# A change to a kernel

A Trainium2 kernel in raw Bass. Each change is traced through the code before it is run; then its result is given, and at the end why.

## The inputs

From the reference program:

~~~python
D_MODEL = 1024
BATCH = 1
SEQ = 1024
DEPTH = 1
DEC_BATCH = 8
DEC_SEQ = 8
PAST_LEN = 256
PAGE_SIZE = 128
BRANCH_W = D_MODEL // 2
GLA_H = 4
GLA_DK = BRANCH_W // (2 * GLA_H)
GLA_DV = BRANCH_W // GLA_H
GLA_LR = 16
GLA_TAU = 16.0
GLA_CHUNK = 64
FOX_HD = 64
FOX_H = BRANCH_W // FOX_HD
FOX_QBLK = 128
CONV_D = BRANCH_W
CONV_W = 3
N_BRANCH = 3
N_EXPERTS = 16
N_GROUPS = 4
EXP_PER_GROUP = N_EXPERTS // N_GROUPS
TOP_K = 2
D_EXPERT = D_MODEL // 4
LN_EPS = 1e-5
DEEPNORM_ALPHA = (2 * DEPTH) ** 0.25
DEEPNORM_BETA = (8 * DEPTH) ** -0.25
IN_SPLITS = (
    ('gla_q', GLA_H * GLA_DK), ('gla_k', GLA_H * GLA_DK), ('gla_v', GLA_H * GLA_DV),
    ('gla_a', GLA_LR), ('gla_r', GLA_H * GLA_DV),
    ('fox_q', FOX_H * FOX_HD), ('fox_k', FOX_H * FOX_HD), ('fox_v', FOX_H * FOX_HD),
    ('fox_f', FOX_H),
    ('conv_b', CONV_D), ('conv_c', CONV_D), ('conv_h', CONV_D),
    ('gate', N_BRANCH * D_MODEL),
)
D_IN = sum(n for _, n in IN_SPLITS)
~~~

The reference program's inputs, by name, type and shape:

~~~text
x_prompt: float32 [1, 1024, 1024]
x_sample: float32 [8, 8, 1024]
cache_fox_k: float32 [1, 20, 128, 8, 64]
cache_fox_v: float32 [1, 20, 128, 8, 64]
cache_fox_logf: float32 [1, 20, 128, 8]
state_gla: float32 [1, 8, 4, 64, 128]
state_conv: float32 [1, 8, 2, 512]
page_table: int32 [8, 2]
w_in: float32 [1, 1024, 7704]
w_gla_a2: float32 [1, 16, 256]
b_gla_a: float32 [1, 256]
gla_norm_g: float32 [1, 512]
b_fox_f: float32 [1, 8]
conv_w: float32 [1, 3, 512]
w_branch: float32 [1, 3, 512, 1024]
w_out: float32 [1, 1024, 1024]
ln1_g: float32 [1, 1024]
ln1_b: float32 [1, 1024]
w_router: float32 [1024, 16]
b_router: float32 [16]
w_e_gate: float32 [1, 16, 1024, 256]
w_e_up: float32 [1, 16, 1024, 256]
w_e_down: float32 [1, 16, 256, 1024]
ln2_g: float32 [1, 1024]
ln2_b: float32 [1, 1024]
~~~

## The kernel

This version passes the check below. Parts that the changes do not touch are left out, as marked.

~~~python
from contextlib import ExitStack
import concourse.bass as bass
import numpy as np
from concourse import mybir
F32 = mybir.dt.float32
F32R = mybir.dt.float32r
I32 = mybir.dt.int32
U32 = mybir.dt.uint32
BF16 = mybir.dt.bfloat16
ALU = mybir.AluOpType
ACT = mybir.ActivationFunctionType
X = mybir.AxisListType.X
D = 1024
KC = D // 128
SEQ = 1024
DB, DT = 8, 8
TOK = SEQ + DB * DT
BW = 512
H_GLA, DK, DV = 4, 64, 128
LR = 16
H_FOX, HD = 8, 64
CHUNK = 64
PAGE = 128
NPAGE = 2
# ... lines 25 to 33 left out
BIG = 1.0e30
class Chain:
    def __init__(self, eng, sem, start=0):
        self.eng, self.sem, self.n = eng, sem, start
# ... lines 38 to 44 left out
    last = [n for n in nums if n + 1 not in nums]
# ... lines 46 to 52 left out
def f32(ap):
    return ap.bitcast(F32)
# ... lines 55 to 87 left out
def project_slab(sh, eng, n, first=0, last_unit=9):
# ... lines 89 to 179 left out
    def sb(name, shape, dt=F32):
        return ctx.enter_context(nc.sbuf_tensor("sm_" + name, shape, dt))
    def sem(name):
        return sh.front_sem("sm_" + name)
# ... lines 184 to 190 left out
    zero, loaded, head, tail, ready = (sem(n) for n in ("zero", "loaded", "head", "tail", "ready"))
    act_s, dve_s, lf_ready, lf_tr, stored, c_ready, pool_s, lf_out = (
        sem(n) for n in ("act", "dve", "lf_ready", "lf_tr", "stored", "c_ready", "pool", "lf_out"))
# ... lines 194 to 270 left out
        def sb(name, shape, dt=F32):
            return ctx.enter_context(nc.sbuf_tensor("cv_" + name, shape, dt))
        def sem(name):
            return sh.front_sem("cv_" + name)
        rows = sb("rows", [19, BW])
# ... lines 276 to 285 left out
        stored, st_ready, st_tr, st_out = sem("stored"), sem("st_ready"), sem("st_tr"), sem("st_out")
# ... lines 287 to 407 left out
def stage_gla(nc, sh):
    NCH = SEQ // CHUNK
    with ExitStack() as ctx:
        def sb(name, shape, dt=F32):
            return ctx.enter_context(nc.sbuf_tensor("gl_" + name, shape, dt))
        def sem(name):
            return sh.front_sem("gl_" + name)
# ... lines 415 to 424 left out
        S = sb("S", [128, 4, 2 * DV])
        S0 = sb("S0", [128, DB, 2 * DV])
        qz = sb("qz", [128, 9 * 64])
        decay = sb("decay", [128, NCH + DB])
# ... lines 429 to 466 left out
        POOL_DONE = 8 + 3 + 7
# ... lines 468 to 658 left out
        def _(eng):
            ch = Chain(eng, dve_s)
            for p in range(2):
# ... lines 662 to 754 left out
                for h in range(2):
# ... lines 756 to 765 left out
                    eng.tensor_tensor(T[:, 2, :].bitcast(F32R), T[:, 0, :], T[:, 1, :], ALU.subtract).then_inc(ol_ready, 1)
# ... lines 767 to 769 left out
def stage_fox(nc, sh):
    RW, RH = 2, 4
# ... lines 772 to 774 left out
    with ExitStack() as ctx:
        def sb(name, shape, dt=F32):
            return ctx.enter_context(nc.sbuf_tensor("fx_" + name, shape, dt))
        def sem(name):
            return sh.front_sem("fx_" + name)
# ... lines 780 to 787 left out
        v = sb("v", [128, 8, BW])
        P, PT = sb("P", [128, 3, SEQ]), sb("PT", [128, 2, 8, 128])
        cb = sb("cb", [128, 4, SEQ])
        o_tm = sb("o_tm", [128, 2, 2, HD])
        oh, ol = sb("oh", [128, 2, 128], F32R), sb("ol", [128, 2, 128], F32R)
        low, rsum, rinv = sb("low", [128, 4, 2]), sb("rsum", [128, 4, 2]), sb("rinv", [128, 2, 2])
        mpos, ident16 = sb("mpos", [128, 128], BF16), sb("ident16", [128, 128], BF16)
        mf = sb("mf", [128, 128])
        (pool_s, w_head, w_tail, unit_mm, unit_free, k_head, q_head, s_mm, s_out, exp_done, p_tr, pt_out, pv_done,
         dve_s, o_out, oT_tr, oT_hi, oT_lo, v_st, k_st) = (sem(n) for n in (
# ... lines 798 to 803 stand in the diff
            return 1 if Q % 8 < 4 else 2
        s_no, out_no, chunk_no, k_chunk = {}, {}, {}, {}
# ... lines 806 to 817 left out
        def last(table, Q, h=None):
# ... lines 819 to 829 left out
        def _(eng):
            def rows(p):
                if p >= 2:
                    eng.wait_ge(s_out, last(out_no, 8 * (p - 2) + 7, 1) + 1)
                for h in range(2):
                    eng.dma_start(cb[:, 2 * (p % 2) + h, :],
                                  sh.c_dram[0, 2 * p + h:2 * p + h + 1, 0:SEQ].broadcast_to([128, SEQ])).then_inc(c_in[p % 2], 16)
            def store_keys(p):
                eng.wait_ge(pt_out, k_chunk[p, 2] + 1)
# ... lines 839 to 845 left out
            ch(eng.affine_select(out=mf[:, :], in_=mf[:, :], compare_op=ALU.is_ge, fill=BIG, base=0,
                                 pattern=[[-1, 128]], channel_multiplier=1))
# ... lines 848 to 853 left out
            eng.dma_start(sh.sample_fox_v[0].rearrange("b t h d -> (b t) (h d)"), sh.vs[:, :]).then_inc(v_st, 16)
            store_keys(0)
            for Q in range(NQ):
                p, qt = divmod(Q, 8)
                eng.wait_ge(oT_lo, Q + 1)
                store_branch(sh, eng, 1, slice(128 * p, 128 * p + 128), slice(128 * qt, 128 * qt + 128),
                             oh[:, Q % 2, :], ol[:, Q % 2, :], o_st[Q % 2])
                if p < 3 and qt == 4:
                    store_keys(p + 1)
                if p < 2 and qt == 7:
                    rows(p + 2)
            for i in range(2):
                eng.wait_ge(o_st[i], 32 * (NQ // 2))
            eng.wait_ge(v_st, 32)
            eng.wait_ge(k_st, 32 * 4)
# ... lines 869 to 879 stand in the diff
                if n < kq_unit(1, 0, 0):
                    if n >= 4:
# ... lines 882 to 884 left out
            def values(half, t):
# ... lines 886 to 888 left out
                for k in range(KC):
                    for j, (x, w) in enumerate(((sh.xh, w_hi), (sh.xl, w_hi), (sh.xh, w_lo))):
                        mm = eng.matmul(out, x[:, k, 128 * t:128 * t + m], w[:, 2 * half:2 * half + 2, k, :],
                                        start=(k == 0 and j == 0), stop=(k == KC - 1 and j == 2))
                mm.then_inc(unit_mm, 1)
            def project(p, m, g, k0, k1):
# ... lines 895 to 901 left out
                for k in range(k0, k1):
                    for j, (w, x) in enumerate(((w_hi, sh.xh), (w_hi, sh.xl), (w_lo, sh.xh))):
                        mm = eng.matmul(out, w[:, b % RH, k, :], x[:, k, t0:t0 + tn],
                                        start=(k == 0 and j == 0), stop=(k == KC - 1 and j == 2), skip_group_check=True)
                if k1 == KC:
                    mm.then_inc(unit_mm, 1)
# ... lines 908 to 912 left out
            def transpose_keys(p, g):
                C = k_chunk[p, g]
                eng.wait_ge(unit_free, kq_unit(p, 0, g) + 1)
                if C >= 2:
                    eng.wait_ge(pt_out, C - 1)
                for i in range(3):
                    m = 128 if 3 * g + i < 8 else 64
                    mm = eng.transpose(sh.ps[0:m, 5 + C % 2, 128 * i:128 * i + 128],
                                       kT[:, (3 * p + g) % 2, 128 * i:128 * i + m], sh.ident[:, :])
                mm.then_inc(p_tr, 1)
# ... lines 923 to 942 left out
            def transpose_probs(Q, h):
                I = 2 * Q + h
                eng.wait_ge(exp_done, I + 1)
                for c in range(n_chunk(Q)):
                    C = chunk_no[Q, h, c]
                    if C >= 2:
                        eng.wait_ge(pt_out, C - 1)
                    for t in range(4 * c, min(4 * c + 4, Q % 8 + 1)):
                        mm = eng.transpose(sh.ps[:, 5 + C % 2, 128 * (t % 4):128 * (t % 4) + 128],
                                           P[:, I % 3, 128 * t:128 * t + 128], sh.ident[:, :])
                    mm.then_inc(p_tr, 1)
# ... lines 954 to 957 left out
            def weigh_values(Q, h):
                p, qt = divmod(Q, 8)
                if h == 0 and Q >= 1:
                    eng.wait_ge(oT_lo, Q)
                eng.wait_ge(pt_out, last(chunk_no, Q, h) + 1)
                for t in range(qt + 1):
                    mm = eng.matmul(sh.ps[:, 7, 64 * h:64 * h + 64], PT[:, h, t, :],
                                    v[:, t, 64 * (2 * p + h):64 * (2 * p + h) + 64],
                                    start=(h == 0 and t == 0), stop=(t == qt), skip_group_check=True)
                mm.then_inc(pv_done, 1)
# ... lines 968 to 994 left out
        def _(eng):
# ... lines 996 to 1007 left out
            def place_keys(p, g):
                n = kq_unit(p, 0, g)
                t0, tn = GROUPS[g]
                pn = min(tn, SEQ - t0)
                eng.wait_ge(unit_mm, n + 1)
                if p >= 2:
                    eng.wait_ge(s_mm, last(s_no, 8 * (p - 2) + 7) + 1)
                bank = sh.ps[:, unit_bank(n), :]
                eng.activation(kh[:, p % 2, t0:t0 + pn], bank[:, 0:pn], ACT.Copy)
                if g == 2:
                    eng.activation(sh.kTs[:, p, :], bank[:, pn:tn], ACT.Copy)
                i = 3 * p + g
                if i >= 2:
                    eng.wait_ge(p_tr, k_chunk[(i - 2) // 3, (i - 2) % 3] + 1)
                eng.activation(kT[:, i % 2, 0:tn], bank[:, 0:tn], ACT.Copy).then_inc(k_head, 1)
# ... lines 1023 to 1037 left out
            def store_key_tiles(p, g):
                C = k_chunk[p, g]
# ... lines 1040 to 1054 left out
            def place_probs(Q, h):
                if Q >= 1:
                    eng.wait_ge(pv_done, 2 * (Q - 1) + h + 1)
                for c in range(n_chunk(Q)):
                    C = chunk_no[Q, h, c]
                    eng.wait_ge(p_tr, C + 1)
                    nt = min(4, Q % 8 + 1 - 4 * c)
                    eng.activation(PT[:, h, 4 * c:4 * c + nt, :].rearrange("p t n -> p (t n)"),
                                   sh.ps[:, 5 + C % 2, 0:128 * nt], ACT.Copy).then_inc(pt_out, 1)
# ... lines 1064 to 1107 left out
        def _(eng):
# ... lines 1109 to 1129 left out
            def lowest(Q, h):
# ... lines 1131 to 1135 left out
                for c in range(n_chunk(Q)):
# ... lines 1137 to 1140 left out
                    eng.tensor_tensor_reduce(out=P[:, I % 3, k0:k0 + n], in0=sh.ps[:, s_bank(Q, h, c), 0:n],
                                             in1=cb[:, 2 * (p % 2) + h, k0:k0 + n], scale=1.0,
                                             scalar=low[:, I % 4, 0:1] if c else 3.0e38, op0=ALU.add, op1=ALU.min,
                                             accum_out=low[:, I % 4, c:c + 1]).then_inc(s_out, 1)
            def normalise(Q):
                ch(eng.reciprocal(rinv[:, Q % 2, :], rsum[:, Q % 4, :]))
                eng.wait_ge(pv_done, 2 * Q + 2)
                if Q >= 2:
                    eng.wait_ge(oT_tr, Q - 1)
                eng.tensor_tensor(o_tm[:, Q % 2, :, :], sh.ps[:, 7, 0:128].rearrange("p (h d) -> p h d", h=2),
                                  rinv[:, Q % 2, :].unsqueeze(2).broadcast_to([128, 2, HD]), ALU.mult).then_inc(o_out, 1)
            def out_tail(Q):
                eng.wait_ge(oT_hi, Q + 1)
                eng.tensor_tensor(ol[:, Q % 2, :], sh.ps[:, 7, 128:256], f32(oh[:, Q % 2, :]), ALU.subtract).then_inc(oT_lo, 1)
# ... lines 1155 to 1164 left out
            for Q in range(NQ):
# ... lines 1166 to 1176 left out
                if Q < 16 and Q % 8 == 5:
                    tail(8 + 2 * (Q // 8))
                eng.wait_ge(exp_done, 2 * Q + 2)
# ... lines 1180 to 1399 stand in the diff
        eng.wait_ge(sh.g_split, n)
    for c in range(2):
        col = (2 * cp + c) * 128
        eng.dma_start(raw[:, c, 0:8, :],
                      sh.w_in[0, :, bass.ds(GATE + col + j * D, 128)].rearrange("(k p) n -> p k n", p=128)
                      ).then_inc(sh.g_loaded, 16)
        eng.dma_start(raw[:, c, 8:12, :],
                      sh.w_branch[0, bass.ds(j, 1), :, col:col + 128].rearrange("o (k p) n -> p (o k) n", p=128)
                      ).then_inc(sh.g_loaded, 16)
def head_gates(sh, eng, n, s):
    raw, hi, _lo = weight_views(sh, 2, 12)
    eng.wait_ge(sh.g_loaded, 64 * (n + 1))
    eng.activation(hi[:, s % 2], raw, ACT.Copy).then_inc(sh.g_head, 1)
def tail_gates(sh, eng, n, s):
    raw, hi, lo = weight_views(sh, 2, 12)
    eng.wait_ge(sh.g_head, n + 1)
    eng.tensor_tensor(lo[:, s % 2], raw, f32(hi[:, s % 2]), ALU.subtract).then_inc(sh.g_split, 1)
def stage_gates(nc, sh):
    UJ = 24
    with ExitStack() as ctx:
        def sb(name, shape, dt=F32):
            return ctx.enter_context(nc.sbuf_tensor("gt_" + name, shape, dt))
        def sem(name):
            return sh.front_sem("gt_" + name)
        _w_raw, w_hi, w_lo = weight_views(sh, 2, 12)
        oh, ol = sb("oh", [128, 4, TOK], F32R), sb("ol", [128, 4, TOK], F32R)
# ... lines 1426 to 1437 left out
        def _(eng):
            def branch(j, last):
                eng.wait_ge(m_done, UJ * j + 1)
                for dst, src in ((oh, sh.oT_hi), (ol, sh.oT_lo)):
                    eng.dma_start(f32(dst[:, :, :]), src[bass.ds(j, 1)].rearrange("o (k p) n -> p (o k) n", p=128)
# ... lines 1443 to 1448 stand in the diff
        @block.tensor
        def _(eng):
            def branch(j):
                eng.wait_ge(m_done, UJ * j + 1)
                for s in range(4):
                    eng.wait_ge(split, 4 * j + s + 1)
                    for c in range(2):
                        for kind, bank0, ks, hi, lo, done in (("gate", 0, range(8), sh.xh, sh.xl, gate_mm),
                                                              ("branch", 4, range(4), oh, ol, br_mm)):
# ... lines 1458 to 1474 left out
        def _(eng):
            def branch(j, last):
                for s in range(4):
# ... lines 1478 to 1480 left out
                        eng.wait_ge(gate_mm, UJ * j + v + 1)
                        eng.activation(sg[:, v % 4, 0:tn], sh.ps[:, v % 4, 0:tn], ACT.Sigmoid).then_inc(sg_ready, 1)
# ... lines 1483 to 1488 stand in the diff
        @block.vector
        def _(eng):
            eng.wait_ge(m_clear, 1)
            def branch(j, last):
                for s in range(4):
                    for u in range(6):
# ... lines 1495 to 1501 left out
                        eng.wait_ge(mul_done, UJ * j + v + 1)
                        eng.tensor_tensor(sh.m[:, fb, t0:t0 + tn], sh.m[:, fb, t0:t0 + tn], sg[:, v % 4, 0:tn],
# ... lines 1504 to 1509 stand in the diff
def tile_rows(t):
    return (128 * t, 0) if t < 8 else (TOK - 128, 64)
def stage_out(nc, sh):
    with ExitStack() as ctx:
        def sb(name, shape, dt=F32):
            return ctx.enter_context(nc.sbuf_tensor("wo_" + name, shape, dt))
        def sem(name):
            return sh.front_sem("wo_" + name)
# ... lines 1518 to 1534 left out
        stored = [sh.dma_sem(f"wo_stored{i}") for i in range(3)]
        block = ctx.enter_context(nc.Block())
        @block.sync
        def _(eng):
            for k in range(KC):
                if k >= 2:
                    eng.wait_ge(w_tail, k - 1)
                eng.dma_start(w_raw[:, k % 2, :], sh.w_out[0, 128 * k:128 * k + 128, :]).then_inc(w_in[k % 2], 16)
                if k == 1:
                    for dst, src in ((gb, sh.ln1_g), (bb, sh.ln1_b)):
                        eng.dma_start(dst[:, :], src.broadcast_to([128, D])).then_inc(c_in, 16)
# ... lines 1546 to 1680 left out
    def sb(name, shape, dt=F32):
        return ctx.enter_context(nc.sbuf_tensor("rt_" + name, shape, dt))
    def sem(name):
        return ctx.enter_context(nc.semaphore("rt_" + name))
# ... lines 1685 to 1691 left out
    cnt, nt, incl, off, one16 = (sb(n, [128, NE]) for n in ("cnt", "nt", "incl", "off", "one16"))
    tot = sb("tot", [128, NT, NE])
    before_, ones = sb("before", [128, 128]), sb("ones", [128, 128])
# ... lines 1695 to 1706 left out
    (pool_s, dve_s, act_s, exp_in, oh_ready, r_mm, slots_ready, slots_mm) = (sem(n) for n in (
        "pool", "dve", "act", "exp_in", "oh_ready", "r_mm", "slots_ready", "slots_mm"))
    POOL_DONE = 11
# ... lines 1710 to 1831 left out
        def sb(name, shape, dt=F32):
            return ctx.enter_context(nc.sbuf_tensor("mo_" + name, shape, dt))
        def sem(name):
            return ctx.enter_context(nc.semaphore("mo_" + name))
# ... lines 1836 to 1846 left out
        mo.eid, mo.after = sb("eid", [1, NTILE], I32), sb("after", [1, NE], I32)
# ... lines 1848 to 2098 left out
def stage_combine(nc, sh):
    with ExitStack() as ctx:
        def sb(name, shape, dt=F32):
            return ctx.enter_context(nc.sbuf_tensor("co_" + name, shape, dt))
        def sem(name):
            return ctx.enter_context(nc.semaphore("co_" + name))
        RB = 5
# ... lines 2106 to 2109 left out
        (c_in, dve_s, var_ready, std_ready, rstd_ready, n_ready, g_ready, o_ready, r_ready) = (sem(n) for n in (
            "c_in", "dve", "var_ready", "std_ready", "rstd_ready", "n_ready", "g_ready", "o_ready", "r_ready"))
        t_in = [sem(f"t_in{i}") for i in range(RB)]
        x_in = [sem(f"x_in{i}") for i in range(RB)]
        stored = [sem(f"stored{i}") for i in range(RB)]
# ... lines 2115 to 2197 left out
def build(nc, ins, outs, upto=99):
    sh = Shared()
    sh.x_prompt = ins["x_prompt"]
    sh.x_sample = ins["x_sample"]
    sh.cache_fox_k = ins["cache_fox_k"]
    sh.cache_fox_v = ins["cache_fox_v"]
    sh.cache_fox_logf = ins["cache_fox_logf"]
    sh.state_gla = ins["state_gla"]
    sh.state_conv = ins["state_conv"]
    sh.page_table = ins["page_table"]
    sh.w_in = ins["w_in"]
    sh.w_gla_a2 = ins["w_gla_a2"]
    sh.b_gla_a = ins["b_gla_a"]
    sh.gla_norm_g = ins["gla_norm_g"]
    sh.b_fox_f = ins["b_fox_f"]
    sh.conv_w = ins["conv_w"]
    sh.w_branch = ins["w_branch"]
    sh.w_out = ins["w_out"]
    sh.ln1_g = ins["ln1_g"]
    sh.ln1_b = ins["ln1_b"]
    sh.w_router = ins["w_router"]
    sh.b_router = ins["b_router"]
    sh.w_e_gate = ins["w_e_gate"]
    sh.w_e_up = ins["w_e_up"]
    sh.w_e_down = ins["w_e_down"]
    sh.ln2_g = ins["ln2_g"]
    sh.ln2_b = ins["ln2_b"]
    sh.y_prompt = outs["y_prompt"]
    sh.y_sample = outs["y_sample"]
    sh.prompt_fox_k = outs["prompt_fox_k"]
    sh.prompt_fox_v = outs["prompt_fox_v"]
    sh.prompt_fox_logf = outs["prompt_fox_logf"]
    sh.prompt_gla = outs["prompt_gla"]
    sh.prompt_conv = outs["prompt_conv"]
    sh.sample_fox_k = outs["sample_fox_k"]
    sh.sample_fox_v = outs["sample_fox_v"]
    sh.sample_fox_logf = outs["sample_fox_logf"]
    sh.sample_gla = outs["sample_gla"]
    sh.sample_conv = outs["sample_conv"]
    sh.oT_hi = nc.dram_tensor("oT_hi", [3, BW, TOK], F32, kind="Internal").ap()
    sh.oT_lo = nc.dram_tensor("oT_lo", [3, BW, TOK], F32, kind="Internal").ap()
    sh.y_dram = nc.dram_tensor("y_dram", [NSLOT, D], F32, kind="Internal").ap()
    sh.x1_dram = nc.dram_tensor("x1_dram", [TOK, D], F32, kind="Internal").ap()
    sh.c_dram = nc.dram_tensor("c_dram", [4, H_FOX, TOK], F32, kind="Internal").ap()
    with ExitStack() as ctx:
        def sb(name, shape, dt=F32):
            return ctx.enter_context(nc.sbuf_tensor(name, shape, dt))
        sems, used = ctx.enter_context(ExitStack()), []
        early_sems, sh.early = ctx.enter_context(ExitStack()), []
        def sem(name):
            used.append(sems.enter_context(nc.semaphore(name)))
            return used[-1]
# ... lines 2250 to 2252 left out
        sh.front_sem = early_sem
        sh.dma_sem = lambda name: ctx.enter_context(nc.semaphore(name))
        sh.ps = ctx.enter_context(nc.psum_tensor("ps", [128, 8, 512], F32))
        sh.ident = sb("ident", [128, 128])
        sh.w_loaded, sh.w_head, sh.w_split = sem("w_loaded"), sem("w_head"), sem("w_split")
        sh.fm_ready = sem("fm_ready")
        sh.g_loaded, sh.g_head, sh.g_split = sem("g_loaded"), sem("g_head"), sem("g_split")
        sh.fm_free = [sem("fm_free0"), sem("fm_free1")]
        sh.lg = sb("lg", [128, NT, NE])
        sh.slots = sb("slots", [128, 2, NT], U32)
        with ExitStack() as dense:
# ... lines 2264 to 2268 left out
            with ExitStack() as front:
                def fsb(name, shape, dt=F32):
                    return front.enter_context(nc.sbuf_tensor(name, shape, dt))
                sh.w_raw, sh.w_hi, sh.w_lo = weight_views(sh, 3, KC)
                stage_x(nc, sh)
                with ExitStack() as gla:
                    def gsb(name, shape, dt=F32):
                        return gla.enter_context(nc.sbuf_tensor(name, shape, dt))
# ... lines 2277 to 2281 left out
                    stage_conv(nc, sh)
                    stage_gla(nc, sh)
                sh.qs = fsb("qs", [128, 4, DB * DT])
# ... lines 2285 to 2290 stand in the diff
            if upto < 1:
                return
# ... lines 2293 to 2320 left out
    for name, shape in _OUTS:
# ... lines 2322 to 2325 left out
~~~

## The check

Each version is built for the chip and then run in the instruction-level simulator with its race detector on. The run must end, and the outputs must be finite and agree with the reference within bounds. A version can fail by a data race, a semaphore race, a deadlock, NaN or inf, wrong values, a read of memory that it has not written, or a refusal by the build. The simulator fills memory that was never written with NaN and refuses most reads of bytes that still belong to an earlier tile.

## Change 1, to the kernel above

~~~diff
--- before.py
+++ after.py
@@ -798,6 +798,7 @@
              "pool", "w_head", "w_tail", "unit_mm", "unit_free", "k_head", "q_head", "s_mm", "s_out", "exp_done",
              "p_tr", "pt_out", "pv_done", "dve", "o_out", "oT_tr", "oT_hi", "oT_lo", "v_st", "k_st"))
         w_in, c_in, o_st = ([sem(f"{n}{i}") for i in range(2)] for n in ("w_in", "c_in", "o_st"))
+        pages_in = sem("pages_in")
         block = ctx.enter_context(nc.Block())
         GT = [(0, 3), (3, 3), (6, 3)]
         def n_chunk(Q):
@@ -869,11 +870,13 @@
         @block.sync
         def _(eng):
             clear_sems(eng, sh.early)
+            eng.dma_start(sh.pages[:, :], sh.page_table.rearrange("b p -> (b p)").unsqueeze(0)).then_inc(pages_in, 16)
             for n, col in enumerate(FOX_BLOCKS):
                 if n >= RW:
                     eng.wait_ge(w_tail, n - RW + 1)
                 eng.dma_start(w_raw[:, n % RW], sh.w_in[0, :, col:col + 128].rearrange("(k p) n -> p k n", p=128)
                               ).then_inc(w_in[n % RW], 16)
+            eng.wait_ge(pages_in, 16)
         @block.tensor
         def _(eng):
             def open_unit(n):
@@ -1180,220 +1183,265 @@
                 normalise(Q)
             out_tail(NQ - 1)
 def stage_fox_sample(nc, sh):
-    R = H_FOX * DT
+    NP = DB * NPAGE
+    R = 2 * DB * DT
     KN = NPAGE * PAGE + DB * DT
     PAST = NPAGE * PAGE
-    RP = 4
+    RK = 6
     with ExitStack() as ctx:
         def sb(name, shape, dt=F32):
             return ctx.enter_context(nc.sbuf_tensor("fs_" + name, shape, dt))
         def sem(name):
             return sh.front_sem("fs_" + name)
-        pages = sb("pages", [1, DB * NPAGE], I32)
-        kp, vp = sb("kp", [128, RP, NPAGE, BW]), sb("vp", [128, RP, NPAGE, BW])
-        lf = sb("lf", [128, RP, NPAGE, H_FOX])
-        KT = sb("KT", [128, 2, 4, PAST])
-        bias = sb("bias", [H_FOX, 2, KN])
-        cs, cneg = sb("cs", [H_FOX, DB * DT]), sb("cneg", [H_FOX, DB * DT])
-        qbd = sb("qbd", [128, 4, DB, R])
-        head = sb("head", [H_FOX, R])
-        headc = sb("headc", [H_FOX, 2, R])
-        tsel = sb("tsel", [DT, R])
-        base, window = sb("base", [DT, 128]), sb("window", [R, 128])
-        after, ones = sb("after", [128, 128]), sb("ones", [128, KN])
-        P, PT = sb("P", [R, 2, KN]), sb("PT", [128, 2, 3, R])
-        mx, nm, rsum, rinv = (sb(n, [R, DB]) for n in ("mx", "nm", "rsum", "rinv"))
-        oT = sb("oT", [128, 4, DB * DT])
+        kp, vp = sb("kp", [128, RK, BW]), sb("vp", [128, NP, BW])
+        lf = sb("lf", [128, DB, NPAGE, H_FOX])
+        KT = sb("KT", [128, 2, 4, 128])
+        at = sb("at", [128, NPAGE * DB, H_FOX])
+        ST = sb("ST", [128, 2, NPAGE * DB, 2, DT])
+        qbd = sb("qbd", [128, 4, DB, 2, DT])
+        cneg = sb("cneg", [H_FOX, DB * DT])
+        selh = sb("selh", [H_FOX, 4, R])
+        tsel, tmask = sb("tsel", [DT, R]), sb("tmask", [DT, DB * DT])
+        bsel, bmask = sb("bsel", [DB, R]), sb("bmask", [DB, DB * DT])
+        after, ones = sb("after", [128, 128]), sb("ones", [128, 128])
+        P = sb("P", [128, 2, KN])
+        PT, PTn = sb("PT", [128, 2, NPAGE, R]), sb("PTn", [DB * DT, 2, R])
+        mx, nm, rsum, rinv = (sb(n, [128, 4]) for n in ("mx", "nm", "rsum", "rinv"))
         oh, ol = sb("oh", [128, 4, DB * DT], F32R), sb("ol", [128, 4, DB * DT], F32R)
-        (pool_s, dve_s, small_in, k_tr, k_out, b_mm, b_out, w_mm, w_out, s_mm, nm_ready, exp_done, p_ready,
-         p_tr, pt_out, pv_mm, o_out, oT_hi, oT_lo, stored) = (sem(n) for n in (
-             "pool", "dve", "small_in", "k_tr", "k_out", "b_mm", "b_out", "w_mm", "w_out", "s_mm",
-             "nm_ready", "exp_done", "p_ready", "p_tr", "pt_out", "pv_mm", "o_out", "oT_hi", "oT_lo", "stored"))
-        k_in, v_in = ([sem(f"{n}_in{i}") for i in range(RP)] for n in "kv")
+        (pool_s, dve_s, c_in, lf_in, k_tr, k_out, a_mm, a_out, st_mm, st_out, s_mm, nm_ready, exp_done, p_ready,
+         p_tr, pt_out, pn_out, pv_mm, oT_hi, oT_lo, stored, q_ready) = (sem(n) for n in (
+             "pool", "dve", "c_in", "lf_in", "k_tr", "k_out", "a_mm", "a_out", "st_mm", "st_out", "s_mm",
+             "nm_ready", "exp_done", "p_ready", "p_tr", "pt_out", "pn_out", "pv_mm", "oT_hi", "oT_lo", "stored", "q_ready"))
+        k_in = [sem(f"k_in{i}") for i in range(RK)]
+        v_in = sem("v_in")
         block = ctx.enter_context(nc.Block())
+        last_page = sh.cache_fox_k.shape[1] - 1
+        def page(eng, i):
+            return eng.value_load(sh.pages[0:1, i:i + 1], min_val=0, max_val=last_page)
         @block.gpsimd
         def _(eng):
             ch = Chain(eng, pool_s)
-            for m in (head, tsel):
-                ch(eng.memset(m[:, :], 0.0))
-            hv = head[:, :].rearrange("p (h t) -> p h t", h=H_FOX)
-            tv = tsel[:, :].rearrange("p (h t) -> p h t", h=H_FOX)
-            ch(eng.affine_select(out=hv, in_=hv, compare_op=ALU.not_equal, fill=1.0, base=0,
-                                 pattern=[[-1, H_FOX], [0, DT]], channel_multiplier=1))
-            ch(eng.affine_select(out=tv, in_=tv, compare_op=ALU.not_equal, fill=1.0, base=0,
-                                 pattern=[[0, H_FOX], [-1, DT]], channel_multiplier=1))
-            off = (DB - 1) * DT
-            ch(eng.memset(base[:, :], 0.0))
-            ch(eng.affine_select(out=base[:, :], in_=base[:, :], compare_op=ALU.is_ge, fill=-BIG, base=-off,
-                                 pattern=[[1, 128]], channel_multiplier=0))
-            ch(eng.affine_select(out=base[:, :], in_=base[:, :], compare_op=ALU.is_ge, fill=-BIG, base=off,
-                                 pattern=[[-1, 128]], channel_multiplier=1))
             ch(eng.memset(after[:, :], 1.0))
             ch(eng.affine_select(out=after[:, :], in_=after[:, :], compare_op=ALU.is_gt, fill=0.0, base=0,
                                  pattern=[[-1, 128]], channel_multiplier=1))
             ch(eng.memset(ones[:, :], 1.0))
-            ch(eng.memset(qbd[:, :, :, :], 0.0))
+            for m, fill, pattern in ((tsel, 1.0, [[0, 2 * DB], [-1, DT]]), (bsel, 1.0, [[-1, DB], [0, 2 * DT]]),
+                                     (bmask, 0.0, [[-1, DB], [0, DT]])):
+                ch(eng.memset(m[:, :], 0.0 if fill else -BIG))
+                view = m[:, :].rearrange("p (a b) -> p a b", a=pattern[0][1])
+                ch(eng.affine_select(out=view, in_=view, compare_op=ALU.not_equal, fill=fill, base=0, pattern=pattern,
+                                     channel_multiplier=1))
+            ch(eng.memset(tmask[:, :], 0.0))
+            view = tmask[:, :].rearrange("p (b t) -> p b t", b=DB)
+            ch(eng.affine_select(out=view, in_=view, compare_op=ALU.is_ge, fill=-BIG, base=0, pattern=[[0, DB], [-1, DT]],
+                                 channel_multiplier=1))
+            ch(eng.memset(selh[:, :, :], 0.0))
             for p in range(4):
-                for h in range(2):
-                    r, at = slice(64 * h, 64 * h + 64), 16 * p + 8 * h
-                    ch(eng.tensor_copy(qbd[r, p, :, at:at + 8], sh.qs[r, p, :].rearrange("p (b t) -> p b t", b=DB)))
-            for s in range(2):
-                tail_gates(sh, eng, s, s)
-        POOL_DONE = 19
+                view = selh[:, p, :].rearrange("p (b h t) -> p b h t", b=DB, h=2)
+                ch(eng.affine_select(out=view, in_=view, compare_op=ALU.not_equal, fill=1.0, base=-2 * p,
+                                     pattern=[[0, DB], [-1, 2], [0, DT]], channel_multiplier=1))
+            for i in range(NP):
+                n = page(eng, i)
+                eng.dma_start(vp[:, i, :], sh.cache_fox_v[0, bass.ds(n, 1)].rearrange("o s h d -> (o s) (h d)")
+                              ).then_inc(v_in, 16)
+            tail_gates(sh, eng, 0, 0)
+        POOL_DONE = 3 + 6 + 2 + 5
         @block.sync
         def _(eng):
-            eng.dma_start(pages[:, :], sh.page_table.rearrange("b p -> (b p)").unsqueeze(0)).then_inc(small_in, 16)
-            eng.wait_ge(small_in, 16)
-            for b in range(DB):
-                if b >= RP:
-                    eng.wait_ge(b_mm, b - RP + 1)
-                page = [eng.value_load(pages[0:1, NPAGE * b + g:NPAGE * b + g + 1], min_val=0,
-                                       max_val=sh.cache_fox_k.shape[1] - 1) for g in range(NPAGE)]
-                for g in range(NPAGE):
-                    eng.dma_start(kp[:, b % RP, g, :], sh.cache_fox_k[0, bass.ds(page[g], 1)].rearrange("o s h d -> (o s) (h d)")
-                                  ).then_inc(k_in[b % RP], 16)
-                    eng.dma_start(lf[:, b % RP, g, :], sh.cache_fox_logf[0, bass.ds(page[g], 1)].rearrange("o s h -> (o s) h")
-                                  ).then_inc(k_in[b % RP], 16)
-                if b >= RP:
-                    eng.wait_ge(pv_mm, b - RP + 1)
-                for g in range(NPAGE):
-                    eng.dma_start(vp[:, b % RP, g, :], sh.cache_fox_v[0, bass.ds(page[g], 1)].rearrange("o s h d -> (o s) (h d)")
-                                  ).then_inc(v_in[b % RP], 16)
-                if b == 0:
-                    eng.dma_start(cs[:, :], sh.c_dram[0, :, SEQ:TOK]).then_inc(small_in, 16)
-                    eng.dma_start(cneg[:, :], sh.c_dram[1, :, SEQ:TOK]).then_inc(small_in, 16)
-                if b == RP - 1:
-                    load_gates(sh, eng, 0, 0, 0)
-            load_gates(sh, eng, 0, 1, 1)
-            eng.wait_ge(oT_lo, 1)
+            for i in range(NP):
+                if i >= RK:
+                    eng.wait_ge(k_tr, i - RK + 1)
+                n = page(eng, i)
+                eng.dma_start(kp[:, i % RK, :], sh.cache_fox_k[0, bass.ds(n, 1)].rearrange("o s h d -> (o s) (h d)")
+                              ).then_inc(k_in[i % RK], 16)
+                eng.dma_start(lf[:, i // NPAGE, i % NPAGE, :],
+                              sh.cache_fox_logf[0, bass.ds(n, 1)].rearrange("o s h -> (o s) h")).then_inc(lf_in, 16)
+                if i == 0:
+                    eng.dma_start(cneg[:, :], sh.c_dram[1, :, SEQ:TOK]).then_inc(c_in, 16)
+            load_gates(sh, eng, 0, 0, 0)
+            eng.wait_ge(oT_lo, 2)
             for dst, src in ((sh.oT_hi, oh), (sh.oT_lo, ol)):
                 eng.dma_start(dst[1, :, SEQ:TOK].rearrange("(c p) n -> p c n", p=128), f32(src[:, :, :])).then_inc(stored, 16)
             eng.wait_ge(stored, 32)
+        def st_bank(p):
+            return sh.ps[:, 2 + p // 2, 256 * (p % 2):256 * (p % 2) + 256]
         @block.tensor
         def _(eng):
+            def transpose_keys(i):
+                eng.wait_ge(k_in[i % RK], 16 * (i // RK + 1))
+                if i >= 2:
+                    eng.wait_ge(k_out, i - 1)
+                for p in range(4):
+                    mm = eng.transpose(sh.ps[:, i % 2, 128 * p:128 * p + 128], kp[:, i % RK, 128 * p:128 * p + 128],
+                                       sh.ident[:, :])
+                mm.then_inc(k_tr, 1)
+            def past_scores(i):
+                b, g = divmod(i, NPAGE)
+                if i == 0:
+                    eng.wait_ge(q_ready, 2)
+                eng.wait_ge(k_out, i + 1)
+                for p in range(4):
+                    at0 = 128 * g + 16 * b
+                    mm = eng.matmul(st_bank(p)[:, at0:at0 + 16], KT[:, i % 2, p, :],
+                                    qbd[:, p, b].rearrange("p h t -> p (h t)"), start=True, stop=True, skip_group_check=True)
+                mm.then_inc(st_mm, 1)
+            def decay():
+                eng.wait_ge(lf_in, 16 * NP)
+                rows = [lf[:, :, g, :] for g in range(NPAGE)]
+                eng.matmul(sh.ps[:, 4, 0:64], after[:, :], rows[0], start=True, stop=False, skip_group_check=True)
+                eng.matmul(sh.ps[:, 4, 0:64], ones[:, :], rows[1], start=False, stop=True, skip_group_check=True)
+                eng.matmul(sh.ps[:, 4, 64:128], after[:, :], rows[1], start=True, stop=True,
+                           skip_group_check=True).then_inc(a_mm, 1)
+            def row_scores(p):
+                out = sh.ps[:, 5 + p % 2, :]
+                if p >= 2:
+                    eng.wait_ge(exp_done, p - 1)
+                new = out[:, PAST:KN]
+                eng.matmul(new, qbd[:, p].rearrange("p b h t -> p (b h t)"), sh.kTs[:, p, :], start=True, stop=False,
+                           skip_group_check=True)
+                eng.matmul(new, selh[:, p, :], cneg[:, :], start=False, stop=False, skip_group_check=True)
+                eng.matmul(new, tsel[:, :], tmask[:, :], start=False, stop=False, skip_group_check=True)
+                eng.matmul(new, bsel[:, :], bmask[:, :], start=False, stop=True, skip_group_check=True)
+                eng.wait_ge(st_out, p + 1)
+                for g in range(NPAGE):
+                    mm = eng.transpose(out[:, 128 * g:128 * g + 128],
+                                       ST[:, p % 2, DB * g:DB * g + DB].rearrange("p b h t -> p (b h t)"), sh.ident[:, :])
+                mm.then_inc(s_mm, 1)
+            def transpose_probs(p):
+                eng.wait_ge(p_ready, p + 1)
+                if p >= 2:
+                    eng.wait_ge(pt_out, p - 1)
+                    eng.wait_ge(pn_out, p - 1)
+                bank = sh.ps[:, 7 * (1 - p % 2), :]
+                eng.transpose(bank[0:64, 256:384], P[:, p % 2, PAST:KN], sh.ident[:, :])
+                for g in range(NPAGE):
+                    mm = eng.transpose(bank[:, 128 * g:128 * g + 128], P[:, p % 2, 128 * g:128 * g + 128], sh.ident[:, :])
+                mm.then_inc(p_tr, 1)
+            def weigh_values(p):
+                cc = slice(128 * p, 128 * p + 128)
+                out = sh.ps[:, 1, cc]
+                if p == 0:
+                    eng.wait_ge(v_in, 16 * NP)
+                eng.wait_ge(pn_out, p + 1)
+                eng.wait_ge(pt_out, p + 1)
+                eng.matmul(out, sh.vs[:, cc], PTn[:, p % 2, :], start=(p == 0), stop=False, skip_group_check=True)
+                for i in range(NP):
+                    b, g = divmod(i, NPAGE)
+                    mm = eng.matmul(out[:, 16 * b:16 * b + 16], vp[:, i, cc], PT[:, p % 2, g, 16 * b:16 * b + 16],
+                                    start=False, stop=(i == NP - 1), skip_group_check=True)
+                mm.then_inc(pv_mm, 1)
+            for i in range(NP + 1):
+                if i < NP:
+                    transpose_keys(i)
+                if i >= 1:
+                    past_scores(i - 1)
             eng.wait_ge(pool_s, POOL_DONE)
-            eng.matmul(sh.ps[0:R, 7, 0:128], tsel[:, :], base[:, :], start=True, stop=True).then_inc(w_mm, 1)
-            eng.wait_ge(w_out, 1)
-            def transpose_keys(b):
-                r = b % RP
-                eng.wait_ge(k_in[r], 64 * (b // RP + 1))
-                if b >= 1:
-                    eng.wait_ge(k_out, 2 * b)
-                for g in range(NPAGE):
-                    for c in range(4):
-                        last = eng.transpose(sh.ps[:, g, 128 * c:128 * c + 128], kp[:, r, g, 128 * c:128 * c + 128],
-                                             sh.ident[:, :])
-                    last.then_inc(k_tr, 1)
-                if b >= 1:
-                    eng.wait_ge(b_out, b)
-                eng.matmul(sh.ps[0:H_FOX, 2, 0:128], lf[:, r, 0, :], after[:, :], start=True, stop=False)
-                eng.matmul(sh.ps[0:H_FOX, 2, 0:128], lf[:, r, 1, :], ones[:, 0:128], start=False, stop=True)
-                eng.matmul(sh.ps[0:H_FOX, 2, 128:256], lf[:, r, 1, :], after[:, :], start=True,
-                           stop=True, skip_group_check=True).then_inc(b_mm, 1)
-            def scores(b):
-                r = b % 2
-                eng.wait_ge(b_out, b + 1)
-                eng.wait_ge(k_out, 2 * b + 2)
-                if b >= 2:
-                    eng.wait_ge(exp_done, b - 1)
-                out = sh.ps[0:R, 3 + r, 0:KN]
-                eng.matmul(out, head[:, :], bias[:, r, :], start=True, stop=False, skip_group_check=True)
-                eng.matmul(out, headc[:, r, :], ones[0:H_FOX, :], start=False, stop=False, skip_group_check=True)
-                for c in range(4):
-                    eng.matmul(out[:, 0:PAST], qbd[:, c, b, :], KT[:, r, c, :], start=False, stop=False,
-                               skip_group_check=True)
-                    eng.matmul(out[:, PAST:], qbd[:, c, b, :], sh.kTs[:, c, :], start=False, stop=False,
-                               skip_group_check=True)
-                w0 = (DB - 1 - b) * DT
-                eng.matmul(out[:, PAST:], sh.ident[0:R, 0:R], window[:, w0:w0 + DB * DT], start=False, stop=True,
-                           skip_group_check=True).then_inc(s_mm, 1)
-            def transpose_probs(b):
-                r = b % 2
-                eng.wait_ge(p_ready, b + 1)
-                if b >= 1:
-                    eng.wait_ge(pt_out, b)
-                for g, n in enumerate((128, 128, 64)):
-                    last = eng.transpose(sh.ps[0:n, 5, R * g:R * g + R], P[:, r, 128 * g:128 * g + n],
-                                         sh.ident[0:R, 0:R])
-                last.then_inc(p_tr, 1)
-            def weigh_values(b):
-                r, rp = b % 2, b % RP
-                eng.wait_ge(pt_out, b + 1)
-                eng.wait_ge(v_in[rp], 32 * (b // RP + 1))
-                if b >= 1:
-                    eng.wait_ge(o_out, b)
-                for c in range(4):
-                    out, cc = sh.ps[:, 6, R * c:R * c + R], slice(128 * c, 128 * c + 128)
-                    eng.matmul(out, vp[:, rp, 0, cc], PT[:, r, 0, :], start=(c == 0), stop=False, skip_group_check=True)
-                    eng.matmul(out, vp[:, rp, 1, cc], PT[:, r, 1, :], start=False, stop=False, skip_group_check=True)
-                    last = eng.matmul(out, sh.vs[:, cc], PT[0:64, r, 2, :], start=False, stop=True, skip_group_check=True)
-                last.then_inc(pv_mm, 1)
-            for i in range(DB + 3):
-                for step, b in ((transpose_keys, i), (transpose_probs, i - 2), (scores, i - 1), (weigh_values, i - 3)):
-                    if 0 <= b < DB:
-                        step(b)
+            decay()
+            eng.wait_ge(c_in, 16)
+            row_scores(0)
+            row_scores(1)
+            transpose_probs(0)
+            row_scores(2)
+            weigh_values(0)
+            transpose_probs(1)
+            row_scores(3)
+            weigh_values(1)
+            transpose_probs(2)
+            weigh_values(2)
+            transpose_probs(3)
+            weigh_values(3)
+        def place_probs(eng, p):
+            eng.wait_ge(p_tr, p + 1)
+            if p >= 2:
+                eng.wait_ge(pv_mm, p - 1)
+            eng.activation(PT[:, p % 2].rearrange("p g n -> p (g n)"), sh.ps[:, 7 * (1 - p % 2), 0:256],
+                           ACT.Copy).then_inc(pt_out, 1)
         @block.scalar
         def _(eng):
-            for b in range(DB):
-                r = b % 2
-                eng.wait_ge(nm_ready, b + 1)
-                if b >= 2:
-                    eng.wait_ge(p_tr, b - 1)
-                eng.activation(P[:, r, :], sh.ps[0:R, 3 + r, 0:KN], ACT.Exp, bias=nm[:, b:b + 1],
-                               accum_out=rsum[:, b:b + 1]).then_inc(exp_done, 1)
-                if b == RP:
-                    head_gates(sh, eng, 0, 0)
-            head_gates(sh, eng, 1, 1)
-            eng.wait_ge(o_out, DB)
-            eng.activation(oh[:, :, :], oT[:, :, :], ACT.Copy).then_inc(oT_hi, 1)
+            for i in range(0, NP, 2):
+                eng.wait_ge(k_tr, i + 1)
+                if i >= 2:
+                    eng.wait_ge(st_mm, i - 1)
+                    eng.wait_ge(k_out, i)
+                eng.activation(KT[:, 0].rearrange("p c n -> p (c n)"), sh.ps[:, 0, :], ACT.Copy).then_inc(k_out, 1)
+            for p in range(4):
+                eng.wait_ge(nm_ready, p + 1)
+                if p >= 2:
+                    eng.wait_ge(p_tr, p - 1)
+                eng.activation(P[:, p % 2, :], sh.ps[:, 5 + p % 2, 0:KN], ACT.Exp, bias=nm[:, p:p + 1],
+                               accum_out=rsum[:, p:p + 1]).then_inc(exp_done, 1)
+                if p >= 1:
+                    place_probs(eng, p - 1)
+            place_probs(eng, 3)
+            head_gates(sh, eng, 0, 0)
+            eng.wait_ge(pv_mm, 4)
+            o = sh.ps[:, 1, :].rearrange("p (c b h t) -> p c b h t", c=4, b=DB, h=2)
+            for h in range(2):
+                r = slice(64 * h, 64 * h + 64)
+                for p in range(4):
+                    mm = eng.activation(oh[r, p, :].rearrange("p (b t) -> p b t", b=DB), o[r, p, :, h, :], ACT.Copy)
+                mm.then_inc(oT_hi, 1)
         @block.vector
         def _(eng):
             ch = Chain(eng, dve_s)
-            eng.wait_ge(w_mm, 1)
-            eng.tensor_copy(window[:, :], sh.ps[0:R, 7, 0:128]).then_inc(w_out, 1)
-            eng.wait_ge(small_in, 48)
-            eng.wait_ge(pool_s, POOL_DONE)
-            def place_keys(b):
-                r = b % 2
-                for g in range(NPAGE):
-                    eng.wait_ge(k_tr, 2 * b + g + 1)
-                    if b >= 2:
-                        eng.wait_ge(s_mm, b - 1)
-                    eng.tensor_copy(KT[:, r, :, 128 * g:128 * g + 128],
-                                    sh.ps[:, g, :].rearrange("p (c n) -> p c n", c=4)).then_inc(k_out, 1)
-                ch(eng.tensor_tensor(headc[:, r, :].rearrange("p (h t) -> p h t", h=H_FOX),
-                                     head[:, :].rearrange("p (h t) -> p h t", h=H_FOX),
-                                     cs[:, DT * b:DT * b + DT].unsqueeze(1).broadcast_to([H_FOX, H_FOX, DT]), ALU.mult))
-                ch(eng.tensor_copy(bias[:, r, PAST:], cneg[:, :]))
-                eng.wait_ge(b_mm, b + 1)
-                eng.tensor_copy(bias[:, r, 0:PAST], sh.ps[0:H_FOX, 2, 0:PAST]).then_inc(b_out, 1)
-            def maximum(b):
-                eng.wait_ge(s_mm, b + 1)
-                ch(eng.reduce_max(mx[:, b:b + 1], sh.ps[0:R, 3 + b % 2, 0:KN], axis=X))
-                eng.tensor_scalar(nm[:, b:b + 1], mx[:, b:b + 1], -1.0, None, ALU.mult).then_inc(nm_ready, 1)
-            def normalise(b):
-                eng.wait_ge(exp_done, b + 1)
-                ch(eng.reciprocal(rinv[:, b:b + 1], rsum[:, b:b + 1]))
-                eng.tensor_scalar(P[:, b % 2, :], P[:, b % 2, :], rinv[:, b:b + 1], None, ALU.mult).then_inc(p_ready, 1)
-            def place_probs(b):
-                r = b % 2
-                eng.wait_ge(p_tr, b + 1)
-                if b >= 2:
-                    eng.wait_ge(pv_mm, b - 1)
-                ch(eng.tensor_copy(PT[0:64, r, 2, :], sh.ps[0:64, 5, 2 * R:3 * R]))
-                eng.tensor_copy(PT[:, r, 0:2, :], sh.ps[:, 5, 0:2 * R].rearrange("p (g n) -> p g n", g=2)).then_inc(pt_out, 1)
-            def place_output(b):
-                eng.wait_ge(pv_mm, b + 1)
-                o = sh.ps[:, 6, 0:4 * 80].rearrange("p (c n) -> p c n", c=4)
-                eng.tensor_copy(oT[0:64, :, DT * b:DT * b + DT], o[0:64, :, 0:DT])
-                eng.tensor_copy(oT[64:128, :, DT * b:DT * b + DT], o[64:128, :, DT:2 * DT]).then_inc(o_out, 1)
-            for i in range(DB + 3):
-                for step, b in ((normalise, i - 2), (place_keys, i), (place_probs, i - 2), (maximum, i - 1),
-                                (place_output, i - 3)):
-                    if 0 <= b < DB:
-                        step(b)
-            eng.wait_ge(oT_hi, 1)
-            eng.tensor_tensor(ol[:, :, :], oT[:, :, :], f32(oh[:, :, :]), ALU.subtract).then_inc(oT_lo, 1)
+            ch(eng.memset(qbd[:, :, :, :, :], 0.0))
+            for h in range(2):
+                r = slice(64 * h, 64 * h + 64)
+                for p in range(4):
+                    last = eng.tensor_copy(qbd[r, p, :, h, :], sh.qs[r, p, :].rearrange("p (b t) -> p b t", b=DB))
+                last.then_inc(q_ready, 1)
+            for i in range(1, NP, 2):
+                eng.wait_ge(k_tr, i + 1)
+                if i >= 2:
+                    eng.wait_ge(st_mm, i - 1)
+                eng.wait_ge(k_out, i)
+                eng.tensor_copy(KT[:, 1].rearrange("p c n -> p (c n)"), sh.ps[:, 1, :]).then_inc(k_out, 1)
+            def add_decay(p):
+                if p >= 2:
+                    eng.wait_ge(s_mm, p - 1)
+                eng.tensor_tensor(ST[:, p % 2], st_bank(p).rearrange("p (i h t) -> p i h t", h=2, t=DT),
+                                  at[:, :, 2 * p:2 * p + 2].unsqueeze(3).broadcast_to([128, NPAGE * DB, 2, DT]),
+                                  ALU.add).then_inc(st_out, 1)
+            def maximum(p):
+                eng.wait_ge(s_mm, p + 1)
+                ch(eng.reduce_max(mx[:, p:p + 1], sh.ps[:, 5 + p % 2, 0:KN], axis=X))
+                eng.tensor_scalar(nm[:, p:p + 1], mx[:, p:p + 1], -1.0, None, ALU.mult).then_inc(nm_ready, 1)
+            def normalise(p):
+                eng.wait_ge(exp_done, p + 1)
+                ch(eng.reciprocal(rinv[:, p:p + 1], rsum[:, p:p + 1]))
+                eng.tensor_scalar(P[:, p % 2, :], P[:, p % 2, :], rinv[:, p:p + 1], None, ALU.mult).then_inc(p_ready, 1)
+            def place_new(p):
+                eng.wait_ge(pt_out, p + 1)
+                if p >= 2:
+                    eng.wait_ge(pv_mm, p - 1)
+                eng.tensor_copy(PTn[:, p % 2, :], sh.ps[0:64, 7 * (1 - p % 2), 256:384]).then_inc(pn_out, 1)
+            eng.wait_ge(a_mm, 1)
+            ch(eng.tensor_copy(at[:, :, :].rearrange("p i h -> p (i h)"), sh.ps[:, 4, 0:128]))
+            eng.wait_ge(st_mm, NP)
+            add_decay(0)
+            add_decay(1)
+            maximum(0)
+            add_decay(2)
+            normalise(0)
+            maximum(1)
+            add_decay(3)
+            normalise(1)
+            place_new(0)
+            maximum(2)
+            normalise(2)
+            place_new(1)
+            maximum(3)
+            normalise(3)
+            place_new(2)
+            place_new(3)
+            o = sh.ps[:, 1, :].rearrange("p (c b h t) -> p c b h t", c=4, b=DB, h=2)
+            eng.wait_ge(oT_hi, 2)
+            for h in range(2):
+                r = slice(64 * h, 64 * h + 64)
+                for p in range(4):
+                    last = eng.tensor_tensor(ol[r, p, :].rearrange("p (b t) -> p b t", b=DB), o[r, p, :, h, :],
+                                             f32(oh[r, p, :]).rearrange("p (b t) -> p b t", b=DB), ALU.subtract)
+                last.then_inc(oT_lo, 1)
 def load_gates(sh, eng, j, cp, n):
     raw = weight_views(sh, 2, 12)[0]
     if not isinstance(n, int) or n > 0:
@@ -1443,6 +1491,7 @@
                                   ).then_inc(o_in, 16)
                 for s in range(2 if last else 4):
                     load_gates(sh, eng, j if s < 2 else j + 1, (s + 2) % 4, 4 * j + s + 2)
+            load_gates(sh, eng, 0, 1, 1)
             with eng.Fori(0, 2) as j:
                 branch(j, False)
             branch(2, True)
@@ -1483,6 +1532,7 @@
                     if not last or s < 2:
                         eng.wait_ge(br_mm, UJ * j + 6 * s + 6)
                         head_gates(sh, eng, 4 * j + s + 2, s)
+            head_gates(sh, eng, 1, 1)
             with eng.Fori(0, 2) as j:
                 branch(j, False)
             branch(2, True)
@@ -1504,6 +1554,7 @@
                                           ALU.add).then_inc(m_done, 1)
                     if not last or s < 2:
                         tail_gates(sh, eng, 4 * j + s + 2, s)
+            tail_gates(sh, eng, 1, 1)
             with eng.Fori(0, 2) as j:
                 branch(j, False)
             branch(2, True)
@@ -2285,6 +2336,7 @@
                 sh.kTs = fsb("kTs", [128, 4, DB * DT])
                 sh.vs = fsb("vs", [DB * DT, BW])
                 sh.front_sem = sem
+                sh.pages = fsb("pages", [1, DB * NPAGE], I32)
                 stage_fox(nc, sh)
                 early_sems.close()
                 stage_fox_sample(nc, sh)
~~~

### Trace

1. Inventory, in diff order.
   - Fox: new semaphore `pages_in`. Sync loads `sh.pages` after `clear_sems` and waits for 16 at its end.
   - `stage_fox_sample`: rewritten per head pair p (4 of them, 128 rows b,h,t) instead of per batch. K goes through ring `kp` (6) on sync, V through `vp` (16 pages) on gpsimd.
   - PSUM: banks 0/1 key transposes, 2/3 past scores, 4 decay, 5/6 row scores, 7/0 probability transposes, 1 output.
   - Gates: `load_gates(0,1,1)`, `head_gates(1,1)`, `tail_gates(1,1)` move into `stage_gates`, the tail now on vector.
   - Build: `sh.pages` is allocated before `stage_fox`.

2. Who writes `sh.pages` before `page(eng, i)` reads it? Sync issues the load in fox and executes `eng.wait_ge(pages_in, 16)` before its part of the block ends. The full 16 means all data landed. Gpsimd and sync read it in the next block, whose boundary separates every stage here. The semaphore is outside `sh.early`, so the clear does not touch it.

3. Space. New bytes per partition: kp 12288, vp 32768, lf 512, KT 4096, at 512, ST 2048, qbd 2048, cneg 256, selh 2048, tsel+tmask+bsel+bmask 1536, after+ones 1024, P 2560, PT 2048, PTn 1024, small 64, oh+ol 2048: 66880. The old stage comes to about 63.5 KB. Fox alone holds v 16384, P 12288, PT 8192 and cb 16384 plus weights and keys, so a 3 KB growth is small. Semaphores grow by 1 in fox and 1 here (28 to 29).

4. Pool count: 3, then 3x2=6, then 2, then 1+4=5, giving 16 = `POOL_DONE`. Views: tsel 16x8, bsel 8x16, bmask 8x8. tsel has 1 where partition equals t. tmask is -BIG where t' > t. bmask is 0 on its own batch, -BIG elsewhere. selh has 1 where head = 2p+h. Each product picks the right row, and two -1e30 terms stay finite.

5. Is dropping `cs` wrong? It was a constant per query row, past and new columns alike, and softmax cancels it. `cneg` remains for new keys. Past decay: page 0 gets `after` x lf0 plus `ones` x lf1; page 1 gets `after` x lf1. Columns 64g+8b+h match `at` [16, 8]. The values agree with the old formula.

6. Key loop. T0 and T1 run free. T2 waits k_out>=1 (bank 0 copied). Scalar copies even i, vector odd. Can the two engines' `k_out` increments swap? Scalar i=2 waits k_out>=2 and vector i=1 waits k_out>=1, so they alternate strictly. KT reuse: copy 2 waits st_mm>=1, past_scores(0) done; copy 15 waits st_mm>=14, past_scores(13) done. PE order T0,T1,S0,T2,S1...T15,S14,S15: S0 needs k_out 1, S15 needs 16. kp slot: load 6 waits k_tr>=1, load 15 waits 10. `k_in` wants 16*(i//6+1), with one DMA in flight per slot. `lf_in` and `v_in` are waited only at their full total of 256.

7. qbd: vector memsets it through `ch`, then copies per half; q_ready 2 gates S0. `ch` must wait after issue, as `maximum` relies on for `mx`; its body is left out. The five-dimensional memset has four contiguous free dims, within the four-pair operand layout.

8. Past scores put keys on partitions, columns 128g+16b+8h+t of a 256 region. Two regions share a bank, and each matmul is a complete start/stop, so cleared bits lose no partial sum. `add_decay` splits into (i h t) = 16,2,8 with i=8g+b, matching `at`. Its broadcast operand has three free dims, and `tensor_tensor` takes three-dimensional patterns, as the Trainium skill's page on DVE scalar operands and state says. One input is PSUM, one SBUF.

9. row_scores: four matmuls finish on columns 256:320 of bank 5/6 before the transposes into 0:256. Do transposes wipe 256:320? The Trainium skill's PSUM page says clearing touches bits, not data. Reuse at p=2 waits exp_done>=1, and the maximum precedes that exp through nm_ready. ST slot reuse waits s_mm>=p-1.

10. Cross-engine order by hand.
   - PE: R0, R1, TP0, R2, W0, TP1, R3, W1, TP2, W2, TP3, W3.
   - Vector: D0, D1, M0, D2, N0, M1, D3, N1, new0, M2, N2, new1, M3, N3, new2, new3.
   - Scalar: E0, E1, place0, E2, place1, E3, place2, place3.
   - TP0 needs N0, from E0, from M0. new0 needs place0, from TP0. M2 needs R2, whose exp_done 1 and st_out 3 are met. place1 needs TP1, after W0, which needs new0. M3 follows new1, needing place1 and R3. E3 needs p_tr 2. place2 follows E3 and needs TP2 and pv_mm 1. new3 needs place3, needing TP3 after W2, needing new2. No cycle.

11. Bank 7/0: scalar reads 0:256, and vector reads 256:384 only after pt_out>=p+1, so the readers never overlap. TP2 waits pt_out>=1 and pn_out>=1. Bank 0's last key copy is covered because S15 waited k_out 16. P slot: E2 waits p_tr 1. PT and PTn slots wait pv_mm>=p-1.

12. Output bank 1: key transposes left bits set. `start=(p == 0)` clears the whole bank once. p=1..3 find their columns clear and overwrite with the `vs` matmul over all 128 columns, then 16 accumulations add 16-column pieces. Did any later start hit bank 1? TP uses 7 and 0, rows use 5 and 6, so no.

13. Tail: scalar copies diagonal blocks after pv_mm 4; vector waits oT_hi 2 before touching bank 1; sync waits oT_lo 2. Column 128c+16b+8h+t and partitions 64h match. P was already normalised.

14. Gates: block 0's raw is split (g_split 1) by gpsimd. Sync's load n=1 waits 1, scalar waits g_loaded 128, vector waits g_head 2, g_split becomes 2. Sync loads before `branch` waits on m_done, and vector splits before its loop. Tensor's second slot waits `split` 2; its alias line is left out. Next load n=2 waits g_split 2. Nothing circular.

15. No fault found. The riskiest new access is the shared output bank 1, closed by `start=(p == 0)` together with the `k_out` wait of 16 before it. Remaining doubt lies in build limits on dynamic gpsimd loads and in unseen semaphore totals. The forecast is a pass.

Verdict before the run: it passes the check (chance of passing: 82 in 100).

### Result

The version passed the check. It also gave the right result on a Trainium2 chip.

## Why change 1 passed

A near version failed with a data race:

~~~text
RaceCondition: Single-core race (core 0)
READ(fs_after) without proper synchronization with prior op WRITE(fs_after) which is Pool instruction #120, but this READ is only synchronized with Pool instructions through #118.
Prior Instruction I-7647 :  PL TensorScalarAffineSelect wait:S[fs_pool]>=1 out=[dt.float32@fs_after_set:[[128, 128], [1, 128]]] in=[R[Pool_zero], dt.float32@fs_after_set:[[128, 128], [1, 128]]] base=0 pattern=[[-1, 128]] channel_multiplier=1 compare_op=AluOpType.is_gt fill_value=nan  update:S[fs_pool]++1
[cut]
~~~

From that version to this one:

~~~diff
--- before.py
+++ after.py
@@ -1336,6 +1336,6 @@
                 if i >= 1:
                     past_scores(i - 1)
+            eng.wait_ge(pool_s, POOL_DONE)
             decay()
-            eng.wait_ge(pool_s, POOL_DONE)
             eng.wait_ge(c_in, 16)
             row_scores(0)
~~~

The easiest place to break is `decay()` on the tensor queue. It uses `after[:, :]` and `ones[:, :]` as stationary operands, and gpsimd writes both in the same block. Its own `eng.wait_ge(lf_in, 16 * NP)` covers only the `lf` loads. The line that orders it is `eng.wait_ge(pool_s, POOL_DONE)`, placed after the key loop and before `decay()`. The chained Pool steps number 3 + 6 + 2 + 5 = 16, equal to `POOL_DONE`, so `after`, `ones`, `tsel`, `tmask`, `bsel`, `bmask` and `selh` are all complete.

The near version calls `decay()` one line before that wait. Its message names a READ of `fs_after` synchronised with Pool only through #118. The prior write is #120, the `affine_select` with `is_gt` and `pattern=[[-1, 128]]`. The reader is not named; it is likely the first `decay()` matmul, the first tensor read of `after`. `ones` would be exposed in the same way (not run).

The rule comes from the message and from the skill page's statement that engines run in parallel and synchronise only through semaphores. In the kernel before the change, the tensor queue waited for `pool_s` before anything else. The key loop can run ahead of it because it reads no constant that Pool writes in this block: `qbd` is now built on vector and gated by `q_ready`.

The trace in hindsight. The gap is in step 4: it recounts the Pool total as 16 but never says where the tensor queue waits for it, and step 5 uses `after` and `ones` in the decay sums without asking who orders those reads. Step 15 names bank 1 as the riskiest access; that argument holds, but the near version's fault lies elsewhere. Steps 7 and 14 rest partly on left-out lines, the body of `Chain` and the tensor queue's `split` name in `stage_gates`. The pass settles the doubts of step 15 about dynamic gpsimd loads and semaphore totals, and bears out the operand shapes that steps 7 and 8 argue for.

To carry over. When one wait at the head of a queue is moved later so that other work can start first, list every operand of each instruction now around it, and check that each helper reading another engine's constants still comes after the wait. Matching the semaphore's total is not enough.
